# A change to a kernel

A Trainium2 kernel in raw Bass. Each change is traced through the code before it is run; then its result is given, and at the end why.

## The inputs

From the reference program:

~~~python
D_MODEL = 1024
BATCH = 1
SEQ = 512
DEPTH = 2
CHUNK = 64
GDN_HEADS = 8
GDN_DK = 128
GDN_DV = 128
GDN_CONV = 4
GDN_QK = GDN_HEADS * GDN_DK
GDN_V = GDN_HEADS * GDN_DV
GDN_IN = 2 * GDN_QK + 2 * GDN_V + 2 * GDN_HEADS
GDN_DT_MIN = 1e-3
GDN_DT_MAX = 1e-1
S5_GROUP = 16
S5_GROUPS = D_MODEL // S5_GROUP
S5_STATE = 64
S5_DT_MIN = 1e-3
S5_DT_MAX = 1e-1
D_FF = 11 * D_MODEL // 4
N_EXPERTS = 8
TOP_K = 2
D_FF_EXPERT = D_FF // 2
N_EVEN = (DEPTH + 1) // 2
N_ODD = DEPTH // 2
ALPHA = (2 * DEPTH) ** 0.25
BETA_INIT = (8 * DEPTH) ** -0.25
LN_EPS = 1e-5
NORM_EPS = 1e-6
HEAD_DIM = 64
A_HEADS = 6
A_NOPE = 64
A_ROPE = 32
A_V = 64
Q_LORA = 768
KV_LORA = 256
ROPE_THETA = 10000.0
B_HEADS = 6
DILATED_PATTERNS = ((128, 1), (512, 4), (2048, 16))
C_HEADS = 4
IDX_HEADS = 8
IDX_DIM = 64
TOPK_MAX = 256
Q_BLOCK = 128
A_WIDTH = A_HEADS * A_V
B_WIDTH = B_HEADS * HEAD_DIM
C_WIDTH = C_HEADS * HEAD_DIM
MIX_WIDTH = A_WIDTH + B_WIDTH + C_WIDTH
N_ALIBI = B_HEADS + C_HEADS
def setup_inputs(seed=0):
    out = dict(first_inputs(seed))
    for name, value in second_inputs(seed + 1).items():
        if name != "x":
            out[name + "_2"] = value
    return out
def setup_inputs(seed=0):
    import zlib
    import numpy as np
    out = dict(_drawn_inputs(seed))
    spreads = {}
    factors = {'gdn_norm_g': 6.693,
     's5_lam_re': 8.0,
     's5_lam_im': 3.652,
     's5_log_dt': 3.563,
     's5_b_re': 4.418,
     's5_b_im': 4.339,
     's5_c_re': 4.316,
     's5_c_im': 4.614,
     'moe_b_router': 8.0,
     'b_ada_2': 6.07,
     'q_norm_g_2': 8.0,
     'kv_norm_g_2': 8.0,
     'w_uk_2': 2.756}
    for name, (base, spread) in spreads.items():
        noise = np.random.default_rng([zlib.crc32(name.encode()), seed]).standard_normal(out[name].shape)
        drawn = base * np.exp(spread * noise) if base else spread * noise
        out[name] = jnp.asarray(drawn.astype(out[name].dtype))
    for name, factor in factors.items():
        out[name] = (out[name] * factor).astype(out[name].dtype)
    return out
~~~

## The kernel

This version passes the check below. Parts that the changes do not touch are left out, as marked.

~~~python
from contextlib import ExitStack
import numpy as np
import concourse.bass as bass
from concourse import mybir
F32 = mybir.dt.float32
F32R = mybir.dt.float32r
ALU = mybir.AluOpType
ACT = mybir.ActivationFunctionType
AX_X = mybir.AxisListType.X
P = 128
D = 1024
KD = D // P
# ... lines 13 to 91 left out
        self.prog, self.name = prog, name
        self.loads, self.after = None, None
# ... lines 94 to 118 left out
        self.prog.dirty, self.prog.turn = self.taken, 1 - self.prog.turn
# ... lines 120 to 191 left out
def project(prog, name, srcs, groups, hi=None, meanwhile=()):
# ... lines 193 to 267 left out
def first_stage(prog, inp, small):
# ... lines 269 to 274 left out
    with Stage(prog, "setup") as st:
# ... lines 276 to 302 left out
        def _(act):
            for t in range(NT):
                for h in range(2):
                    act.wait_ge(turned, 2 * t + h + 1)
                    nc.scalar.activation(features(prog.x_hi, t, h), bank(t, h), ACT.Copy).then_inc(hi_done, 1)
        @st.vector
        def _(dve):
            for t in range(NT):
                for h in range(2):
                    dve.wait_ge(hi_done, 2 * t + h + 1)
                    nc.vector.tensor_tensor(features(prog.x_lo, t, h), bank(t, h), features(prog.x_hi, t, h).bitcast(F32),
                                            ALU.subtract)
def transpose_stage(prog, name, jobs, pool_side=None):
# ... lines 316 to 347 left out
def out_norm(prog, name, gb_src, gate=None, feature=None, last=False, split=True, early=None):
# ... lines 349 to 358 left out
    with ExitStack() as own:
# ... lines 360 to 364 left out
        with Stage(prog, name) as st:
# ... lines 366 to 387 left out
            def _(pe):
# ... lines 389 to 410 left out
                def multiply(h, t, k, w, leave):
                    j = 2 * h + k // 4
                    tiles.quarter(pe, j, k % 4)
                    m = three_pass(nc, ps[:, HALF * h + t, :], [x[:, k, t * P:(t + 1) * P] for x in (prog.x_hi, prog.x_lo)],
# ... lines 415 to 443 left out
            def _(act):
                def x_hi(k):
                    if feature is None:
                        act.wait_ge(turned, k + 1)
                    nc.scalar.activation(prog.x_hi[:, k, :], x_of(k), ACT.Copy).then_inc(x_hi_done, 1)
# ... lines 449 to 455 left out
                def copy_back(t):
                    for h in range(2) if split else (0,):
                        act.wait_ge(back, 2 * t + h + 1)
                        nc.scalar.activation(features(prog.x_hi if split else prog.x_feat, t, h), bank(t, h), ACT.Copy
                                             ).then_inc(act_copied, 1)
                for k in range(KD):
                    if k < tiles.QUARTERS:
                        tiles.split_hi(act, 0, slice(k, k + 1))
                    x_hi(k)
# ... lines 465 to 484 left out
            def _(dve):
                link = linker(dve, dve_link)
                def x_lo(k):
                    dve.wait_ge(x_hi_done, k + 1)
                    nc.vector.tensor_tensor(prog.x_lo[:, k, :], x_of(k), prog.x_hi[:, k, :].bitcast(F32),
# ... lines 490 to 521 left out
                def copy_back(t):
                    if last:
                        return
                    for h in range(2) if split else (1,):
                        if split:
                            dve.wait_ge(act_copied, 2 * t + h + 1)
                            nc.vector.tensor_tensor(features(prog.x_lo, t, h), bank(t, h), features(prog.x_hi, t, h).bitcast(F32),
# ... lines 529 to 532 left out
                for k in range(KD):
                    if k < tiles.QUARTERS:
                        tiles.split_lo(dve, 0, slice(k, k + 1))
                    x_lo(k)
# ... lines 537 to 561 left out
def layer_norm(prog, name, gain, shift_src, last=False, split=True, meanwhile=()):
    nc, ps, acc, x_tok = prog.nc, prog.ps, prog.acc, prog.x_tok
    with ExitStack() as own:
# ... lines 565 to 570 left out
        with Stage(prog, name) as st:
# ... lines 572 to 592 left out
            def copy_out(dve, t):
                for h in range(2) if split else (1,):
                    if split:
                        dve.wait_ge(act_copied, 2 * t + h + 1)
                        nc.vector.tensor_tensor(dst(prog.x_lo, t, h), bank(t, h), dst(prog.x_hi, t, h).bitcast(F32),
# ... lines 598 to 633 left out
            def _(act):
# ... lines 635 to 637 left out
                if not last:
                    for t in range(NT):
                        for h in range(2) if split else (0,):
                            act.wait_ge(turned, 2 * t + h + 1)
                            nc.scalar.activation(dst(prog.x_hi if split else prog.x_feat, t, h), bank(t, h), ACT.Copy
# ... lines 643 to 656 left out
def gdn_conv(prog, name, dests, taps, hi, conv, sq, sums, room, rows):
# ... lines 658 to 660 left out
    with ExitStack() as own:
        padded = prog.sbuf(name + "_padded", [P, 2, PAD + S], own)
        sq_hi, sq_lo = (room[:, n * 2 * S:(n + 1) * 2 * S].rearrange("p (b n) -> p b n", b=2) for n in range(2))
        band = room[:, 4 * S:4 * S + 2 * NQK]
        with Stage(prog, name) as st:
# ... lines 666 to 684 left out
            def _(pe):
# ... lines 686 to 700 left out
                for f in range(NF):
# ... lines 702 to 705 left out
                    for k in range(KD):
                        tiles.quarter(pe, f // 2, k // 2)
                        m = three_pass(nc, ps[:, f % 4, :], [x[:, k, (f % 2) * P:(f % 2 + 1) * P] for x in w],
                                       (prog.x_hi[:, k, :], prog.x_lo[:, k, :]), k == 0, k == KD - 1,
# ... lines 710 to 772 left out
def gdn_z_gates(prog, name, hi, z, ba, params, sums, tabs, neg_a):
# ... lines 774 to 785 left out
    with Stage(prog, name) as st:
# ... lines 787 to 791 left out
        def _(pe):
            keep_busy(prog, LAST_BANK, 2)
            for j in range(len(Z_TILES)):
                w = tiles.take(pe, j)
                for t in range(NT):
# ... lines 797 to 799 left out
                    for k in range(KD):
                        tiles.quarter(pe, j, k // 2)
                        m = three_pass(nc, ps[:, n % BANKS, 0:Z_COLS],
                                       [x[:, k, t * P:(t + 1) * P] for x in (prog.x_hi, prog.x_lo)],
# ... lines 804 to 875 left out
        self.prog, self.nc, self.ps, self.h0 = prog, prog.nc, prog.ps, h0
# ... lines 877 to 939 left out
        self.prog, self.nc, self.ps = prog, prog.nc, prog.ps
# ... lines 941 to 1354 left out
        prog.level_masks = masks[:, :].rearrange("p (l n) -> p l n", n=HB)
# ... lines 1356 to 1400 left out
SC = 4
SQ = PAIRS // SC
QUAD = SQ // 2
IN_ORDER = [gp * SC + b for b in range(SC) for gp in range(2)]
# ... lines 1405 to 1422 left out
class Parameters:
# ... lines 1424 to 1426 left out
    def __init__(self, prog, st, inp, s5):
        self.prog, self.nc, self.inp, self.s5 = prog, prog.nc, inp, s5
# ... lines 1429 to 1435 left out
        room = prog.x_tok[:, :, :].rearrange("p t n -> p (t n)")
        n = 2 * self.QUADS * GC
        self.c = [room[:, i * n:(i + 1) * n].rearrange("p (r q c) -> p r q c", r=2, c=GC) for i in range(2)]
        self.row = room[:, 2 * n:2 * n + D]
        at = 2 * n + D
        self.b, self.tmp = (room[:, at + i * D:at + (i + 1) * D].rearrange("p (r q c) -> p r q c", r=2, c=GC) for i in range(2))
        n = self.QUADS * (STEP + 1) * GC
        self.q = room[:, at:at + 2 * n].rearrange("p (r q i c) -> p r q i c", r=2, q=self.QUADS, c=GC)
        at += 2 * n
        self.q_tmp = room[:, at:at + n].rearrange("p (q i c) -> p q i c", q=self.QUADS, c=GC)
        at, m = at + n, self.QUADS * STEP * GC
        self.p_tmp = room[:, at - n:at - n + m].rearrange("p (q i c) -> p q i c", q=self.QUADS, c=GC)
        self.p = room[:, at:at + 2 * m].rearrange("p (r q i c) -> p r q i c", r=2, q=self.QUADS, c=GC)
# ... lines 1449 to 1649 left out
class S5Room:
    U_RING, HID_RING, Q_RING, HI_RING = 3, 2, 3, 3
    def __init__(self, prog, own):
# ... lines 1653 to 1655 left out
        self.hid = new("hid", [P, self.HID_RING, S])
# ... lines 1657 to 1675 left out
def s5_layer(prog, inp, s5):
    nc, ps, W, ident = prog.nc, prog.ps, prog.weights, prog.ident
    name = "s5_u"
    NS = 2 * SC
    E_BANK, Y_BANK, MISC_BANK = 2, 4, 6
    TOKENS = [slice(gp * GP, (gp + 1) * GP) for gp in range(2)]
    mix = [W.ring[:, b, 0:2 * SQ * P].rearrange("p (q g n) -> p q g n", g=2, n=P) for b in range(SC)]
# ... lines 1683 to 1691 left out
    with ExitStack() as own, Stage(prog, name) as st:
        room = S5Room(prog, own)
        u_blk, into, rot, lag = room.u_blk, room.into, room.rot, room.lag
        proj = Projection(prog, st, name, room.hi, (prog.x_hi, prog.x_lo), groups, (0, 1), 4)
        names = ("turned", "t_copied", "e_ready", "e_read", "lag_ready", "lag_copied", "skip_added", "skip_ready", "wide_ready",
                 "zeroed", "rot_done", "h_ready", "y_ready", "y_copied", "y_turned", "gelu_done", "hid_hi_done", "hid_lo_done",
                 "dve_link", "pool_link", "p_landed")
        (turned, t_copied, e_ready, e_read, lag_ready, lag_copied, skip_added, skip_ready, wide_ready,
         zeroed, rot_done, h_ready, y_ready, y_copied, y_turned, gelu_done, hid_hi_done, hid_lo_done,
         dve_link, pool_link, p_landed) = (st.counter(n) for n in names)
        u_stored = [st.counter(f"u_stored_{n}") for n in range(KD)]
        u_landed, q_landed, placed = ([st.counter(f"{n}_{b}") for b in range(SC)] for n in ("u_landed", "q_landed", "placed"))
        @st.tensor
        def _(pe):
# ... lines 1706 to 1727 left out
            def inputs(b):
# ... lines 1729 to 1732 left out
                for r in range(2):
                    for n in range(SQ):
                        for gp in range(2):
                            m = nc.tensor.matmul(ps[TOKENS[gp], E_BANK + r, n * NJ:(n + 1) * NJ], into[:, r, n, TOKENS[gp]],
                                                 u_blk[:, PAIRS * gp + b * SQ + n, :], start=True, stop=True)
                m.then_inc(e_ready, 1)
            def lags(b, free):
                pe.wait_ge(wide_ready, b + 1)
                pe.wait_ge(q_landed[b], 16)
                for half in range(2):
                    free(half)
                    for n in range(QUAD):
                        out = ps[lag_rows(b), MISC_BANK + half, n * P:(n + 1) * P]
                        for r in range(2):
                            q = half * QUAD + n
                            m = nc.tensor.matmul(out, room.wide[b % 2][:, r, q, :],
                                                 room.q[b % room.Q_RING][:, r, q, 0:STEP, :].rearrange("p i c -> p (i c)"),
                                                 start=(r == 0), stop=(r == 1))
                    m.then_inc(lag_ready, 1)
            def outputs(b):
# ... lines 1753 to 1755 left out
                for n in range(SQ):
                    for gp in range(2):
                        nc.tensor.matmul(ps[TOKENS[gp], Y_BANK + n // QUAD, n % QUAD * P:(n % QUAD + 1) * P],
                                         u_blk[:, PAIRS * gp + b * SQ + n, :], mix[b][:, n, gp, :],
                                         start=(n % QUAD == 0), stop=False)
                pe.wait_ge(h_ready, b + 1)
                for half in range(2):
                    for n in range(half * QUAD, (half + 1) * QUAD):
                        for r in range(2):
                            for gp in range(2):
                                rows = TOKENS[gp]
                                states = room.q[b % room.Q_RING][rows, r, n, 1:STEP + 1, :].rearrange("p i c -> p (i c)")
                                m = nc.tensor.matmul(ps[rows, Y_BANK + half, n % QUAD * P:(n % QUAD + 1) * P],
                                                     room.h[b % 2][rows, r, n, :], states,
                                                     start=False, stop=(n % QUAD == QUAD - 1 and r == 1))
                    m.then_inc(y_ready, 1)
            def turn_back(b, free):
                pe.wait_ge(y_copied, 2 * b + 2)
                for half in range(2):
                    free(half)
                    for i in range(4):
                        m = nc.tensor.transpose(ps[:, MISC_BANK + half, i * P:(i + 1) * P],
                                                room.y[:, 4 * half + i].rearrange("p q c -> p (q c)"), ident)
# ... lines 1779 to 1803 left out
            pe.wait_ge(e_read, SC)
# ... lines 1805 to 1808 left out
        def _(act):
# ... lines 1810 to 1817 left out
                act.wait_ge(e_ready, b)
                act.dma_start(into[:, :, :, :].rearrange("p r q n -> p r (q n)"),
                              prog.p_dram[:, :, chunk(b)].rearrange("p r q i c -> p r (q i c)")).then_inc(p_landed, 16)
            def load_q(b):
                act.dma_start(room.q[b % room.Q_RING], prog.q_dram[:, :, chunk(b)]).then_inc(q_landed[b], 16)
            def copy_u(n):
                act.wait_ge(proj.product, n + 1)
                if n >= room.U_RING:
                    act.wait_ge(u_stored[n - room.U_RING], 16)
                u = room.u_ring[:, n % room.U_RING]
                nc.scalar.activation(u.rearrange("p i j -> p j i"), proj.out(n).rearrange("p (j i) -> p j i", i=STEP), ACT.Copy
                                     ).then_inc(proj.act_copied, 1)
                act.wait_ge(proj.act_copied, n + 1)
                act.dma_start(prog.u_dram[IN_ORDER[n]], u.rearrange("p i j -> p (i j)")).then_inc(u_stored[n], 16)
            def copy_lags(b):
                for half in range(2):
                    act.wait_ge(lag_ready, 2 * b + half + 1)
                    nc.scalar.activation(lag[lag_rows(b), half * QUAD:(half + 1) * QUAD, :],
                                         ps[lag_rows(b), MISC_BANK + half, :].rearrange("p (q n) -> p q n", n=P), ACT.Copy
                                         ).then_inc(lag_copied, 1)
            def copy_y(b):
                if b:
                    act.wait_ge(y_turned, 2 * b)
                for half in range(2):
                    act.wait_ge(y_ready, 2 * b + half + 1)
                    nc.scalar.activation(room.y.rearrange("p i q c -> p q i c")[:, half * QUAD:(half + 1) * QUAD],
                                         ps[:, Y_BANK + half, :].rearrange("p (q i c) -> p q i c", i=STEP, c=GC), ACT.Copy
                                         ).then_inc(y_copied, 1)
            def finish(b):
                for gp in range(2):
                    n = 2 * b + gp
                    f, hid = IN_ORDER[n], room.hid[:, n % room.HID_RING, :]
                    if n >= room.HID_RING:
                        act.wait_ge(hid_lo_done, n - room.HID_RING + 1)
                    by_half = hid.rearrange("p (j h i) -> p h i j", h=2, i=4)
                    for half in range(2):
                        act.wait_ge(y_turned, 2 * b + half + 1)
                        nc.scalar.activation(by_half[:, half],
                                             ps[:, MISC_BANK + half, :].rearrange("p (i g j) -> p g i j", g=2, j=NJ)[:, gp],
                                             ACT.Gelu).then_inc(gelu_done, 1)
                    act.wait_ge(gelu_done, 2 * n + 2)
                    nc.scalar.activation(prog.x_hi[:, f, :], hid, ACT.Copy).then_inc(hid_hi_done, 1)
            next_tables(0)
            load_q(0)
            proj.split_hi(act, 0)
            proj.split_hi(act, 1)
            proj.split_hi(act, 2)
            copy_u(0)
            proj.split_hi(act, 3)
            copy_u(1)
            proj.split_hi(act, 4)
            load_q(1)
            copy_tables(0)
            copy_u(2)
            proj.split_hi(act, 5)
            next_tables(1)
            copy_u(3)
            proj.split_hi(act, 6)
            act.wait_ge(rot_done, 1)
            load_q(2)
            copy_tables(1)
            copy_u(4)
            proj.split_hi(act, 7)
            next_tables(2)
            copy_lags(0)
            copy_u(5)
            copy_tables(2)
            copy_u(6)
            next_tables(3)
            copy_lags(1)
            copy_tables(3)
            copy_u(7)
            copy_y(0)
            load_q(3)
            finish(0)
            copy_lags(2)
            copy_y(1)
            finish(1)
            copy_lags(3)
            copy_y(2)
# ... lines 1898 to 1903 stand in the diff
            tt = nc.vector.tensor_tensor
            def rotations():
                turn = room.turn
                nc.vector.memset(rot[:, 0, :, 0], 1.0)
                nc.vector.memset(rot[:, 1, :, 0], 0.0)
                for part in range(2):
                    m = nc.vector.tensor_copy(rot[:, part, :, 1], s5.pole[:, 1 + part, :])
                link(m)
                n = 1
                while n < NJ - 1:
                    m = min(n, NJ - 1 - n)
                    shape = [P, PAIRS, m]
                    re, im = (rot[:, part, :, 1:m + 1] for part in range(2))
                    top_re, top_im = (rot[:, part, :, n:n + 1].to_broadcast(shape) for part in range(2))
                    t = [x[:, :, 0:m] for x in turn]
                    tt(t[0], re, top_re, ALU.mult)
                    tt(t[1], im, top_im, ALU.mult)
                    tt(t[2], re, top_im, ALU.mult)
                    link(tt(t[3], im, top_re, ALU.mult))
                    tt(rot[:, 0, :, n + 1:n + m + 1], t[0], t[1], ALU.subtract)
                    link(tt(rot[:, 1, :, n + 1:n + m + 1], t[2], t[3], ALU.add))
                    n += m
                dve.sem_inc(rot_done, 1)
            def skip_diagonals():
                half, quarter = skip_room[:, 0:4 * GC], skip_room[:, 4 * GC:6 * GC]
                link(tt(half, ident[:, 0:4 * GC], ident[:, 4 * GC:8 * GC], ALU.add))
                link(tt(quarter, half[:, 0:2 * GC], half[:, 2 * GC:4 * GC], ALU.add))
                link(tt(mask, quarter[:, 0:GC], quarter[:, GC:2 * GC], ALU.add))
                shape = [P, SQ, GC]
                tt(skip, mask.unsqueeze(1).to_broadcast(shape), s5.d_skip.unsqueeze(2).to_broadcast(shape), ALU.mult
                   ).then_inc(skip_ready, 1)
            def angles(b):
                return [rot[:, part, chunk(b), :] for part in range(2)]
            def turn_in(b):
                t, h = room.t, room.h[b % 2]
                shape = [P, 2, SQ, NJ]
                cos, sin = angles(b)
                link(nc.vector.tensor_copy(room.decay, s5.pole[:, 0, chunk(b)].unsqueeze(2).to_broadcast([P, SQ, NJ])))
                nc.vector.memset(room.decay[:, :, 0], 0.0)
                if b >= 2:
                    dve.wait_ge(y_ready, 2 * (b - 2) + 2)
                dve.wait_ge(e_ready, b + 1)
                raw = ps[:, E_BANK:E_BANK + 2, :].rearrange("p r (q j) -> p r q j", j=NJ)
                tt(h, raw, cos.unsqueeze(1).to_broadcast(shape), ALU.mult)
                tt(t[:, 0], raw[:, 1], sin, ALU.mult)
                tt(t[:, 1], raw[:, 0], sin, ALU.mult).then_inc(e_read, 1)
                dve.wait_ge(e_read, b + 1)
                tt(h[:, 0], h[:, 0], t[:, 0], ALU.add)
                link(tt(h[:, 1], h[:, 1], t[:, 1], ALU.subtract))
            def scan(b):
                t, h = room.t, room.h[b % 2]
                decay = room.decay.rearrange("p q j -> p (q j)")
                for r in range(2):
                    m = nc.vector.tensor_tensor_scan(t[:, r].rearrange("p q j -> p (q j)"), decay,
                                                     h[:, r].rearrange("p q j -> p (q j)"), 0.0, ALU.mult, ALU.add)
                link(m)
            def turn_out(b):
                t, h = room.t, room.h[b % 2]
                cos, sin = angles(b)
                late, early = slice(1, NJ), slice(0, NJ - 1)
                nc.vector.memset(h[:, :, :, 0], 0.0)
                tt(h[:, 0, :, late], t[:, 1, :, early], sin[:, :, early], ALU.mult)
                link(tt(h[:, 1, :, late], t[:, 0, :, early], sin[:, :, early], ALU.mult))
                link(tt(t, t, cos.unsqueeze(1).to_broadcast([P, 2, SQ, NJ]), ALU.mult))
# ... lines 1968 to 1980 stand in the diff
            rotations()
            proj.split_lo(dve, 3)
            proj.split_lo(dve, 4)
            turn_in(0)
            proj.split_lo(dve, 5)
            scan(0)
            turn_out(0)
            proj.split_lo(dve, 6)
            turn_in(1)
            proj.split_lo(dve, 7)
            scan(1)
            turn_out(1)
# ... lines 1993 to 2004 stand in the diff
            def widen(b):
                if b >= 2:
                    pool.wait_ge(lag_ready, 2 * (b - 2) + 2)
                for gp in range(2):
                    rows = TOKENS[gp]
                    for r in range(2):
                        link(nc.gpsimd.tensor_copy(room.wide[b % 2][rows, r, :, gp * GC:(gp + 1) * GC], s5.bbar[rows, r, chunk(b), :]))
                pool.sem_inc(wide_ready, 1)
            def zero(b):
                pool.wait_ge(proj.product, SC + b + 1)
                nc.gpsimd.memset(mix[b], 0.0).then_inc(zeroed, 1)
                pool.wait_ge(zeroed, b + 1)
            def add_skip(s):
                pool.wait_ge(lag_copied, s + 1)
                rows, qs = lag_rows(s // 2), half_pairs(s)
                nc.gpsimd.tensor_tensor(lag[rows, qs, 0:GC], lag[rows, qs, 0:GC], skip[rows, qs, :], ALU.add
                                        ).then_inc(skip_added, 1)
                pool.wait_ge(skip_added, s + 1)
            for i in range(2):
                m = nc.gpsimd.memset(room.wide[i], 0.0)
            link(m)
            widen(0)
            widen(1)
            pool.wait_ge(skip_ready, 1)
            for b in range(SC):
                zero(b)
                add_skip(2 * b)
# ... lines 2032 to 2037 stand in the diff
                sp.wait_ge(proj.product, n - RING + 1)
                W.load(sp, W.issued)
                W.issued += 1
            def turn_u(n):
                sp.wait_ge(u_stored[n], 16)
                load_turned(sp, prog.u_dram, u_blk, IN_ORDER[n], u_landed[n // 2])
            def place(b):
                sp.wait_ge(zeroed, b + 1)
                sp.wait_ge(skip_added, 2 * b + 2)
                for i in range(STEP):
                    n, at = (STEP - i) * GC, (STEP - 1 - i) * GC
                    for gp in range(2):
                        rows = LR * b + GC * gp
                        sp.dma_start(mix[b][at:at + GC, :, gp, i * GC:], lag[rows:rows + GC, :, 0:n]).then_inc(placed[b], 16)
            for n in range(RING):
                next_tile(RING + n)
                turn_u(n)
            turn_u(4)
            place(0)
            turn_u(5)
            turn_u(6)
            place(1)
            turn_u(7)
            place(2)
            place(3)
            for b in range(SC):
                sp.wait_ge(y_ready, 2 * b + 2)
                W.load(sp, W.issued)
                W.issued += 1
I32, U32 = mybir.dt.int32, mybir.dt.uint32
PAD = 2 * EXPERTS
CHUNKS = [(c, min(c + UP_COLS, FF_PART)) for c in range(0, FF_PART, UP_COLS)]
N_UP = 2 * len(CHUNKS)
N_DOWN = (FT + 1) // 2
N_TILES = N_UP + N_DOWN
RAW = 3
SPLITS = 3
PIECES = 4
SLOTS = 192
SLOT_PAD = 256
TABLE_COLS = SLOTS + 2 * NT + EXPERTS
assert N_TILES % RAW == 0 and N_TILES % SPLITS == 0
def tile_rows(j):
    if j < N_UP:
        return KD, CHUNKS[j // 2][1] - CHUNKS[j // 2][0]
    return min(2, FT - 2 * (j - N_UP)), D
def tiles_of_chunk(c):
    return range(2 * c, min(2 * c + 2, FT))
class PartStream:
    def __init__(self, prog, st, parts, w1, w3, w2, hi, lo):
        self.prog, self.parts, self.w = prog, parts, (w1, w3, w2)
        self.hi, self.lo = hi, lo
        self.landed = [st.counter(f"landed_{i}") for i in range(RAW)]
        self.hi_done, self.lo_done = st.counter("hi_done"), st.counter("lo_done")
        self.slot_free = st.counter("slot_free")
        self.tile_used = st.counter("tile_used")
        self.first_hi, self.first_lo = None, None
    def in_pieces(self, st):
        self.first_hi, self.first_lo = st.counter("first_hi"), st.counter("first_lo")
    def piece(self, p):
        k, n = tile_rows(0)
        return slice(p * k * n // PIECES, (p + 1) * k * n // PIECES)
    def first_pieces_hi(self, act):
        act.wait_ge(self.landed[0], 16)
        act.wait_ge(self.tile_used, 1)
        for p in range(PIECES):
            cs = self.piece(p)
            self.prog.nc.scalar.activation(self.hi[:, 0, cs], self.raw(0)[:, cs], ACT.Copy
                                           ).then_inc(self.first_hi if p < PIECES - 1 else self.hi_done, 1)
    def first_pieces_lo(self, dve):
        for p in range(PIECES):
            cs = self.piece(p)
            if p < PIECES - 1:
                dve.wait_ge(self.first_hi, p + 1)
            else:
                dve.wait_ge(self.hi_done, 1)
            self.prog.nc.vector.tensor_tensor(self.lo[:, 0, cs], self.raw(0)[:, cs], self.hi[:, 0, cs].bitcast(F32), ALU.subtract
                                              ).then_inc(self.first_lo if p < PIECES - 1 else self.lo_done, 1)
    def first_piece(self, pe, k):
        p = k * PIECES // KD
# ... lines 2118 to 2191 left out
class EndNorm:
    TILES = 3
    def __init__(self, prog, st, small, gamma, beta, gb_src):
        self.prog, self.nc, self.ps, self.acc = prog, prog.nc, prog.ps, prog.acc
# ... lines 2196 to 2237 left out
    def low_parts(self, dve, t):
        for h in range(2):
            dve.wait_ge(self.x_hi_done, 2 * t + h + 1)
            self.nc.vector.tensor_tensor(self.features(self.prog.x_lo, t, h), self.bank(t, h),
                                         self.features(self.prog.x_hi, t, h).bitcast(F32), ALU.subtract)
# ... lines 2243 to 2245 left out
    def high_parts(self, act, t):
        for h in range(2):
            act.wait_ge(self.turned, 2 * t + h + 1)
            self.nc.scalar.activation(self.features(self.prog.x_hi, t, h), self.bank(t, h), ACT.Copy).then_inc(self.x_hi_done, 1)
FREED = (((5, 7), 0), ((0, 1, 2, 3), FT + 3), ((4, 6), FT + 4))
def dense_parts(prog, st, buf, parts, w1, w3, w2, gates, beside=None, end=None):
    nc, ps = prog.nc, prog.ps
    x_hi, x_lo = prog.x_hi, prog.x_lo
# ... lines 2254 to 2265 left out
    def tensor(pe):
        if beside:
            keep_busy(prog, 7, 2)
        for e in parts_of(pe, parts, beside):
            for j in range(N_UP):
# ... lines 2271 to 2281 left out
                for m in tiles_of_chunk(c):
                    cs = slice((m % 2) * P, (m % 2 + 1) * P)
                    for k in range(KD):
                        if opening and m == 0 and k % (KD // PIECES) == 0:
                            S_.first_piece(pe, k)
                        mm = three_pass(nc, ps[:, bank(m, which), :], (wh[:, k, cs], wl[:, k, cs]),
                                        (x_hi[:, k, :], x_lo[:, k, :]), k == 0, k == KD - 1,
# ... lines 2289 to 2338 left out
            nc.tensor.matmul(ps[:, 0, 0:2], x_hi[:, 0, 0:P], x_hi[:, 0, 0:2], start=True, stop=True).then_inc(S_.tile_used, 1)
# ... lines 2340 to 2462 left out
def sparse_parts(prog, st, buf, w1, w3, w2, gates, place, chosen, table):
# ... lines 2464 to 2466 left out
    both = prog.x_hi[:, :, 0:2 * SLOTS]
# ... lines 2468 to 2484 left out
    placer = prog.x_hi[:, :, 2 * SLOTS:2 * SLOTS + P]
    end_hi = [prog.x_hi[:, :, part * P:(part + 1) * P] for part in range(2)]
    end_lo = [prog.x_hi[:, :, 2 * P:3 * P], hid_hi[:, 0:4, 0:2 * P].rearrange("p m (a n) -> p (m a) n", n=P)]
# ... lines 2488 to 2607 left out
    def scalar(act):
# ... lines 2609 to 2612 left out
        def x_hi(n):
# ... lines 2614 to 2616 left out
        def expert(e, last):
# ... lines 2618 to 2633 left out
            if not last:
                x_hi(e + 1)
# ... lines 2636 to 2650 left out
        x_hi(0)
# ... lines 2652 to 2654 left out
    def vector(dve):
# ... lines 2656 to 2664 left out
        def x_lo(n):
# ... lines 2666 to 2710 left out
        def expert(e, last):
# ... lines 2712 to 2731 left out
            if not last:
                x_lo(e + 1)
# ... lines 2734 to 2756 left out
        x_lo(0)
# ... lines 2758 to 2880 left out
def router(prog, inp, gates, place, left, flag, table, gather):
    nc, ps, W = prog.nc, prog.ps, prog.weights
    FILL, TAKEN = -3.0e38, -2.0e38
    with ExitStack() as own:
# ... lines 2885 to 2913 left out
        with Stage(prog, "s5_glu") as st:
# ... lines 2915 to 2941 left out
            def _(pe):
                def multiply(j, t, tile, leave=None):
                    c, r = divmod(j, 2)
                    for k in range(KD):
                        tiles.quarter(pe, j, k // 2)
                        m = three_pass(nc, half(c, r, t), [x[:, k, t * P:(t + 1) * P] for x in (prog.x_hi, prog.x_lo)],
# ... lines 2948 to 2961 left out
                def logits(t):
# ... lines 2963 to 2965 left out
                    for k in range(KD):
                        m = three_pass(nc, logits_out(t), (w_parts[0][:, k, :], w_parts[1][:, k, :]),
                                       [x[:, k, t * P:(t + 1) * P] for x in (prog.x_hi, prog.x_lo)], k == 0, k == KD - 1)
# ... lines 2969 to 3020 left out
            def _(dve):
# ... lines 3022 to 3046 left out
                def copy_out(t):
                    for h in range(2):
                        dve.wait_ge(x_hi_done, 2 * t + h + 1)
                        nc.vector.tensor_tensor(features(prog.x_lo, t, h), bank(t, h), features(prog.x_hi, t, h).bitcast(F32),
# ... lines 3051 to 3125 left out
            def _(act):
# ... lines 3127 to 3135 left out
                def copy_out(t):
                    for h in range(2):
                        act.wait_ge(turned, 2 * t + h + 1)
                        nc.scalar.activation(features(prog.x_hi, t, h), bank(t, h), ACT.Copy).then_inc(x_hi_done, 1)
# ... lines 3140 to 3254 left out
    def __init__(self, prog, st, name, hi, srcs, groups, banks, pieces=1, at=0, size=None):
# ... lines 3256 to 3391 left out
    def __init__(self, prog, st, heads, mem, o_banks, y, choice=None, reload=None):
        self.prog, self.nc, self.ps = prog, prog.nc, prog.ps
# ... lines 3394 to 3526 left out
def attention_index(prog, name, l, groups, hi, qi, ki, wi, relu, causal, choice, loads, table_loads):
# ... lines 3528 to 3530 left out
    with Stage(prog, name) as st:
        proj = Projection(prog, st, name, hi, (prog.x_lo, prog.x_hi), groups, (4, 5, 6, 7))
# ... lines 3533 to 3537 left out
        before = by_token[-1] + 1
# ... lines 3539 to 3577 left out
        def _(act):
            proj.split_hi(act, 0)
            for k in range(KD):
                act.wait_ge(modulated, k + 1)
                nc.scalar.activation(prog.x_lo[:, k, :], prog.x_feat[:, k, :], ACT.Copy).then_inc(x_hi_ready, 1)
# ... lines 3583 to 3598 left out
        def _(dve):
# ... lines 3600 to 3603 left out
            def x_lo(k):
                dve.wait_ge(x_hi_ready, k + 1)
                nc.vector.tensor_tensor(prog.x_hi[:, k, :], prog.x_feat[:, k, :], prog.x_lo[:, k, :].bitcast(F32),
# ... lines 3607 to 3610 left out
            x_lo(0)
            proj.split_lo(dve, 1)
            for k in range(2, KD):
                modulate(k)
                x_lo(k - 1)
                if k == 2:
                    proj.split_lo(dve, 2)
            x_lo(KD - 1)
# ... lines 3619 to 3639 left out
def attention_dilated(prog, name, groups, hi, att_args, first_load, c_all, g, sq, rs, choice):
# ... lines 3641 to 3645 left out
    with Stage(prog, name) as st:
        proj = Projection(prog, st, name, hi, (prog.x_lo, prog.x_hi), groups, (6, 7), 4)
# ... lines 3648 to 3733 left out
def attention_selected(prog, name, att_args, c_all, kr, qa, ka, va, rope, tmp, rope_load, hi, gates):
# ... lines 3735 to 3745 left out
    with Stage(prog, name) as st:
        proj = Projection(prog, st, name, hi, (prog.x_lo, prog.x_hi), gates, (7,), 4, at=1, size=1)
# ... lines 3748 to 3899 left out
def attention_latent(prog, name, l, groups, hi, att_args, gate, mod_gate):
    nc, ps, mods = prog.nc, prog.ps, prog.mods
    A_PAIRS = A_HEADS // 2
    with Stage(prog, name) as st:
        proj = Projection(prog, st, name, hi, (prog.x_lo, prog.x_hi), groups, (6, 7), 4)
# ... lines 3905 to 3968 left out
def attention_layer(prog, inp, l, last):
# ... lines 3970 to 3973 left out
    with ExitStack() as own:
# ... lines 3975 to 3997 left out
        def feature(tile, c, dst, engine):
            return (tile, c, P, None, [(ALL, ALL, dst)], engine)
# ... lines 4000 to 4062 left out
def plan_rest(prog, W, inp):
    w_in = col_tiles(inp["s5_w_in"][0], P)
    W.plan("s5_u", [w_in[f] for f in IN_ORDER])
    prog.p_dram = prog.nc.dram_tensor("s5_p", (P, 2, PAIRS, STEP, GC), F32).ap()
    prog.q_dram = prog.nc.dram_tensor("s5_q", (P, 2, PAIRS, STEP + 1, GC), F32).ap()
    prog.mods = prog.sbuf("mods", [P, DEPTH, 3 * KD])[:, :, :]
    prog.ada_par = prog.sbuf("ada_par", [P, DEPTH, 3 * KD])[:, :, :]
# ... lines 4070 to 4073 left out
    prog.slot_table = inp["slot_table"]
    prog.x_rows = prog.nc.dram_tensor("x_rows", (S, D), F32).ap()
    prog.home_landed = [prog.ctx.enter_context(prog.nc.semaphore(f"home_landed_{t}")) for t in range(NT)]
    prog.row_stored = prog.ctx.enter_context(prog.nc.semaphore("row_stored"))
    prog.second_home = prog.ctx.enter_context(prog.nc.sbuf_tensor("second_home", [P, 2, NT], U32))[:, :, :]
    prog.home_ends = prog.sbuf("home_ends", [P, 4, NT])[:, :, :]
    prog.y_rows = prog.nc.dram_tensor("y_rows", (EXPERTS, SLOTS, D), F32).ap()
    prog.table_loaded = [prog.ctx.enter_context(prog.nc.semaphore(f"table_loaded_{i}")) for i in range(TABLES)]
    prog.table_loads = [0] * TABLES
    for l in range(DEPTH):
        plan_attention(W, inp, l)
    prog.u_dram = prog.nc.dram_tensor("u_turn", (KD, P, S), F32).ap()
# ... lines 4086 to 4089 left out
def lay_out_rest(f, arr, rep):
# ... lines 4091 to 4095 left out
    by_pair = f["s5_d"][0].reshape(2, SC, SQ, GC)
# ... lines 4097 to 4128 left out
def build(nc, inp, out):
    with ExitStack() as ctx:
        prog = Program(nc, ctx)
        prog.out = out
        prog.ps = ctx.enter_context(nc.psum_tensor("ps", [P, 8, BANK], F32))
# ... lines 4134 to 4141 left out
        prog.x_tok = prog.sbuf("x_tok", [P, NT, D])
        (prog.x_feat, prog.x_hi), (prog.x_free, prog.x_lo) = (
            (a[:, :, :], b[:, :, :]) for a, b in (twins(n, [P, KD, S]) for n in ("x_feat", "x_free")))
        prog.acc, acc_r = twins("acc", [P, NT, D])
        prog.split_scratch = acc_r[:, :, :].rearrange("p t n -> p (t n)").rearrange("p (a n) -> p a n", a=2)
        prog.scratch = prog.acc[:, :, :].rearrange("p t n -> p (t n)")
        cst = prog.sbuf("cst", [P, 3 * P])
        prog.ident, prog.ones, prog.tri = (cst[:, i * P:(i + 1) * P] for i in range(3))
        eps = prog.sbuf("eps", [P, 2])
        prog.eps_norm, prog.eps_qk = eps[:, 0:1], eps[:, 1:2]
# ... lines 4152 to 4159 left out
        prog.first_landed = [ctx.enter_context(nc.semaphore(f"first_landed_{j}")) for j in range(RAW)]
        prog.expert_landed = [ctx.enter_context(nc.semaphore(f"expert_landed_{j}")) for j in range(RAW)]
        prog.norm_landed = ctx.enter_context(nc.semaphore("norm_landed"))
        prog.first_rows = ctx.enter_context(nc.semaphore("first_rows"))
        prog.slots_landed = ctx.enter_context(nc.semaphore("slots_landed"))
        plan_rest(prog, W, inp)
        prog.cst, prog.eps = cst[:, :], eps[:, :]
# ... lines 4167 to 4201 left out
~~~

## The check

Each version is built for the chip and then run in the instruction-level simulator with its race detector on. The run must end, and the outputs must be finite and agree with the reference within bounds. A version can fail by a data race, a semaphore race, a deadlock, NaN or inf, wrong values, a read of memory that it has not written, or a refusal by the build. The simulator fills memory that was never written with NaN and refuses most reads of bytes that still belong to an earlier tile.

## Change 1, to the kernel above

~~~diff
--- before.py
+++ after.py
@@ -1898,6 +1898,13 @@
             finish(2)
             copy_y(3)
             finish(3)
+        def split_hid(engine, queue, b):
+            for gp in range(2):
+                n = 2 * b + gp
+                f = IN_ORDER[n]
+                queue.wait_ge(hid_hi_done, n + 1)
+                engine.tensor_tensor(prog.x_lo[:, f, :], room.hid[:, n % room.HID_RING, :], prog.x_hi[:, f, :].bitcast(F32),
+                                     ALU.subtract).then_inc(hid_lo_done, 1)
         @st.vector
         def _(dve):
             link = linker(dve, dve_link)
@@ -1968,13 +1975,6 @@
                 tt(h[:, 0, :, late], t[:, 0, :, early], h[:, 0, :, late], ALU.subtract)
                 link(tt(h[:, 1, :, late], t[:, 1, :, early], h[:, 1, :, late], ALU.add))
                 dve.sem_inc(h_ready, 1)
-            def split_hid(b):
-                for gp in range(2):
-                    n = 2 * b + gp
-                    f = IN_ORDER[n]
-                    dve.wait_ge(hid_hi_done, n + 1)
-                    nc.vector.tensor_tensor(prog.x_lo[:, f, :], room.hid[:, n % room.HID_RING, :], prog.x_hi[:, f, :].bitcast(F32),
-                                            ALU.subtract).then_inc(hid_lo_done, 1)
             for n in range(3):
                 proj.split_lo(dve, n)
             skip_diagonals()
@@ -1993,12 +1993,10 @@
             turn_in(2)
             scan(2)
             turn_out(2)
-            split_hid(0)
             turn_in(3)
             scan(3)
             turn_out(3)
-            for b in range(1, SC):
-                split_hid(b)
+            split_hid(nc.vector, dve, SC - 1)
         @st.gpsimd
         def _(pool):
             link = linker(pool, pool_link)
@@ -2032,6 +2030,9 @@
                 add_skip(2 * b + 1)
                 if b + 2 < SC:
                     widen(b + 2)
+                else:
+                    split_hid(nc.gpsimd, pool, b - 2)
+            split_hid(nc.gpsimd, pool, SC - 2)
         @st.sync
         def _(sp):
             def next_tile(n):
~~~

### Trace

1. The hunks, in the diff's order.
- Hunk 1 adds a stage-level `split_hid(engine, queue, b)`. It waits on `hid_hi_done`, reads `room.hid` and `prog.x_hi`, writes `prog.x_lo[:, f, :]`, and increments `hid_lo_done`.
- Hunk 2 removes the DVE-only `split_hid(b)`, which had the same body.
- Hunk 3 removes the DVE call `split_hid(0)` between `turn_out(2)` and `turn_in(3)`, and replaces the loop over b = 1..3 with `split_hid(nc.vector, dve, SC - 1)`, so DVE keeps n = 6 and 7.
- Hunk 4 has Pool call `split_hid` with b - 2 at b = 2 and b = 3, then with SC - 2 = 2 after the loop. Pool takes n = 0..5.

2. Names and operands. `room`, `hid_hi_done`, `hid_lo_done`, `IN_ORDER` and `prog` exist before the new function is defined. The operands are `room.hid[:, n % 2, :]`, `x_hi[:, f, :].bitcast(F32)` and `x_lo[:, f, :]`, each [128, 512] in SBUF. The Trainium skill's GPSIMD page forbids PSUM to that engine, and none of these is PSUM. Elementwise `tensor_tensor` is a normal operation there, and Pool already runs one in `add_skip`. Each core handles its own partitions, and no Pool subtract reads bytes that an earlier one wrote. The operands raise no fault. No buffer is added, so space does not change.

3. Coverage. Pool does b = 0 (n = 0, 1), b = 1 (n = 2, 3) and b = 2 (n = 4, 5). DVE does b = 3 (n = 6, 7). All eight features of `x_lo` are written exactly once, and `hid_lo_done` still totals 8.

4. Can Pool overwrite `x_lo` while the projection still reads it? The split at b = 2 follows `zero(2)`, which waits only for `proj.product` 7. It also waits for `hid_hi_done` 1. ACT makes that increment in `finish(0)`, after `copy_u(7)`, whose first line is `act.wait_ge(proj.product, n + 1)` with n = 7. All eight products have therefore finished, and the write is ordered after them.

5. Does moving the splits into Pool's queue close a cycle?
- ACT's order is `finish(0)`, `copy_lags(2)`, `copy_y(1)`, `finish(1)`, `copy_lags(3)`, `copy_y(2)`, `finish(2)`, `copy_y(3)`, `finish(3)`.
- Pool at b = 2 needs `lag_copied` 5 and 6, from `copy_lags(2)`, which precedes ACT's first wait on `hid_lo_done`. It then runs n = 0 and 1, whose high parts come from `finish(0)`.
- `finish(1)` waits for `hid_lo_done` >= 1 and 2, and Pool has supplied both by then.
- Pool at b = 3 needs `lag_copied` 7 and 8 from `copy_lags(3)`, after `finish(1)`. `add_skip(6)` and `add_skip(7)` run before the split, so `place(3)` does not depend on that split.
- `finish(2)` waits for 3 and 4, which are Pool's n = 2 and 3. `finish(3)` waits for 5 and 6.
- `widen(2)` and `widen(3)` still run at b = 0 and 1, before any split.
No circle appears in the printed lines. PE lines 1779 to 1803 are left out, but the moved work adds no wait to PE.

6. The removed DVE block took with it waits for `hid_hi_done` 1 and 2 ahead of `turn_in(3)`. Did `turn_in(3)` rely on them? It touches `room.h[1]`, guarded by `dve.wait_ge(y_ready, 2 * (b - 2) + 2)` = 4, and E banks, guarded by `e_ready` 4. Its `room.t` and `room.decay` are DVE work, chained by `link`. Those guards remain, so this hunk loses no needed ordering here.

7. Who increments `hid_lo_done`? Before the change, one in-order engine made all eight increments, so a value of v meant n = 0..v-1 were split. Now Pool makes six and DVE two. ACT's wait is `act.wait_ge(hid_lo_done, n - room.HID_RING + 1)` with HID_RING = 2: n = 2 needs 1, n = 4 needs 3, n = 6 needs 5, n = 7 needs 6.

8. First and middle trips. DVE's first increment needs `hid_hi_done` 7, which ACT makes only at the end of n = 6. For the waits at n = 2..6 the only possible sources are Pool's increments. At n = 6, value 5 means Pool's n = 0..4 are complete, and slot 0, last read by n = 4, is free. Those trips are sound.

9. Last trip, n = 7. ACT enters n = 6 with `hid_lo_done` at 5, so Pool's n = 5 may be unfinished. ACT raises `hid_hi_done` to 7, and DVE, already waiting in `split_hid(nc.vector, dve, 3)`, subtracts n = 6 and increments `hid_lo_done`. That makes 6 without Pool's n = 5. ACT's wait for 6 can pass on either increment. ACT then writes Gelu output into `hid[:, 7 % 2]`, slot 1, which Pool's n = 5 still reads.

10. Does another line order Pool's n = 5 before DVE's n = 6 or ACT's n = 7?
- Pool's n = 5 is its last printed instruction, and its only signal is `hid_lo_done`.
- DVE waits only for `hid_hi_done`, which comes from ACT.
- `y_turned` 7 and 8 come from PE after `y_copied` 8. That chain reaches back to Pool through `placed[3]` and `skip_added` 8, and `skip_added` 8 is earlier than `split_hid(2)`.
- The n = 5 subtract also waits only for `hid_hi_done` 6, so nothing bounds its finish.
The overview page of the Trainium skill says that engines run in parallel and synchronize only through semaphores. Pool and DVE being separate engines, these two increments are unordered.

11. Would ordinary timing hide it? ACT runs `copy_y(3)` and n = 6 between the two, so Pool probably finishes n = 5 first and the values would come out right. That is timing, not order: the wait for 6 can still be met by different increments.

12. Weighing. Coverage, legality, projection order and liveness hold. The defect is the mixed count on `hid_lo_done` at ACT's last ring wait. Its direct form is a wait that either Pool's n = 5 or DVE's n = 6 can satisfy. The unordered read and write of `hid` slot 1 follow from it. The race detector is expected to report the semaphore race first, with a data race on `room.hid` as the next likeliest label.

Verdict before the run: it fails with a semaphore race (chance of passing: 7 in 100).

### Result

The version failed with a semaphore race.

~~~text
SemaphoreRace: DVE (I-9575) increments semaphore 122:even_22 from 6 to 7 and is not ordered after Activation (I-9385)'s wait for it >= 6, which can be met by Pool (I-9669) (incremented it to 6) and also by this update: on hardware the wait may pass after either.
~~~

## Trying a fix

Step 9 found this fault. The message's Activation wait for 6 is `finish(3)`'s ring wait at n = 7; Pool's increment to 6 is its n = 5 split, and DVE's increment from 6 to 7 is the unordered n = 6 split. DVE must first wait for Pool's six increments.

~~~diff
--- before.py
+++ after.py
@@ -1997,4 +1997,5 @@
             scan(3)
             turn_out(3)
+            dve.wait_ge(hid_lo_done, 2 * SC - 2)
             split_hid(nc.vector, dve, SC - 1)
         @st.gpsimd
~~~

With SC = 4 the new wait asks for 6, which only Pool can supply, so both DVE increments follow the ones that ACT's last wait counts. Slot 1 is then free when n = 7 writes it. Pool's n = 5 needs only `hid_hi_done` 6 from `finish(2)`, so no circle closes. The total stays 8 and no counter is added. The remaining risk is a second fault in left-out lines, such as the stage's end. Chance of passing: 90 in 100.

The patched version passed the check.

The pass confirms that DVE's wait for 6 removes the race and closes no circle; the patched version was not run on a chip. It cures the fault: Pool's n = 5 read ends before either DVE increment. It gives up the overlap of DVE's n = 6 with Pool's n = 5. "DVE must first wait" is too strong: a separate counter for DVE would also do. "needs only `hid_hi_done` 6" omits Pool's earlier queued work, such as `add_skip(7)`.

## Why change 1 failed

The deciding rule is the semaphore check's own: an increment that a wait did not count and that could stand in for one it counted must be ordered after that wait, or after the increments that the wait counted. DVE's n = 6 increment is ordered after neither ACT's wait for 6 nor Pool's n = 5 increment. Before the change, DVE alone made all eight increments, in n order. A chip could be harmed too: `ACT.Gelu` could overwrite slot 1 while Pool still reads it, since the overview page says engines synchronize only through semaphores. The run shows the race in the count, not a corrupted value.

The trace in hindsight. The forecast before the first run was right, and steps 8 and 9 decided it. Step 10's chain through `placed[3]` rests on left-out PE lines, and step 5 admits that PE lines are missing. The result agrees with step 10 that no other line orders the two engines' increments. It does not report the data race on `room.hid` that steps 9 and 12 also expect; in the patched version that hazard is gone, because DVE adds to the count only after Pool's six increments.

To carry over. When work behind a counting semaphore is divided between two engines, take each wait value and check that no other engine's increment can arrive before that wait and stand in for the one it needs.
